# Second layer norm: final multiply and shift divided between GpSimd and VectorE, with new completion semaphores

A Trainium2 kernel in raw Bass, reviewed for correctness before it was run.

## The reference

~~~python
import math
import jax, jax.numpy as jnp
from jax import lax
import numpy as np
D_MODEL = 1024
BATCH = 1
SEQ = 2048
DEPTH = 1
N_MIXERS = 2
ATTN_HEADS = 16
ATTN_KV_HEADS = 2
ATTN_HEAD_DIM = 64
WINDOW = 128
BLOCK = 128
ATTN_QKV_WIDTH = (ATTN_HEADS + 2 * ATTN_KV_HEADS) * ATTN_HEAD_DIM
MLSTM_HEADS = 8
MLSTM_QK_DIM = 64
MLSTM_V_DIM = 128
CHUNK = 64
MLSTM_IN_WIDTH = MLSTM_HEADS * (2 * MLSTM_QK_DIM + 2 * MLSTM_V_DIM) + 2 * MLSTM_HEADS
D_FF = 2816
CONV_WIDTH = 3
PLE_DIM = 256
LN_EPS = 1e-5
ALPHA = (2.0 * DEPTH) ** 0.25
BETA = (8.0 * DEPTH) ** -0.25
kernel_name = "hybrid_swa_sink_mlstm_convffn_deepnorm"
def _n_layers_of(r):
    return (DEPTH - r + N_MIXERS - 1) // N_MIXERS
N_ATTN_LAYERS = _n_layers_of(0)
N_MLSTM_LAYERS = _n_layers_of(1)
def layer_norm(x, g, b):
    xf = x.astype(jnp.float32)
    mu = jnp.mean(xf, axis=-1, keepdims=True)
    var = jnp.mean(jnp.square(xf - mu), axis=-1, keepdims=True)
    y = (xf - mu) * lax.rsqrt(var + LN_EPS)
    return (y * g.astype(jnp.float32) + b.astype(jnp.float32)).astype(x.dtype)
def alibi_slopes(n_heads):
    s = 2.0 ** (-8.0 * np.arange(1, n_heads + 1) / n_heads)
    return jnp.asarray(s, dtype=jnp.float32)
def sliding_window_attention(x, w_qkv, b_qkv, sinks, w_o):
    B, S, _ = x.shape
    H, KVH, HD = ATTN_HEADS, ATTN_KV_HEADS, ATTN_HEAD_DIM
    G = H // KVH
    nb = S // BLOCK
    qkv = x @ w_qkv + b_qkv
    q, k, v = jnp.split(qkv, [H * HD, (H + KVH) * HD], axis=-1)
    q = q.reshape(B, nb, BLOCK, KVH, G, HD)
    k = k.reshape(B, nb, BLOCK, KVH, HD)
    v = v.reshape(B, nb, BLOCK, KVH, HD)
    def with_prev(t):
        prev = jnp.concatenate([jnp.zeros_like(t[:, :1]), t[:, :-1]], axis=1)
        return jnp.concatenate([prev, t], axis=2)
    kb, vb = with_prev(k), with_prev(v)
    scores = jnp.einsum('bnqkgd,bnskd->bkgnqs', q, kb).astype(jnp.float32) * (HD ** -0.5)
    qi = jnp.arange(BLOCK)[:, None]
    sj = jnp.arange(2 * BLOCK)[None, :]
    dist = qi + BLOCK - sj
    blk = jnp.arange(nb)[:, None, None]
    key_pos = (blk - 1) * BLOCK + sj[None]
    valid = (dist >= 0)[None] & (dist < WINDOW)[None] & (key_pos >= 0)
    slopes = alibi_slopes(H).reshape(KVH, G)[None, :, :, None, None, None]
    logits = scores - slopes * dist.astype(jnp.float32)
    logits = jnp.where(valid, logits, -jnp.inf)
    sink = sinks.astype(jnp.float32).reshape(KVH, G)[None, :, :, None, None, None]
    m = jnp.maximum(jnp.max(logits, axis=-1, keepdims=True), sink)
    pexp = jnp.exp(logits - m)
    denom = jnp.sum(pexp, axis=-1, keepdims=True) + jnp.exp(sink - m)
    probs = (pexp / denom).astype(vb.dtype)
    out = jnp.einsum('bkgnqs,bnskd->bnqkgd', probs, vb).reshape(B, S, H * HD)
    return out @ w_o
def mlstm(x, w_in, b_gates, w_out):
    B, S, _ = x.shape
    H, DK, DV, L = MLSTM_HEADS, MLSTM_QK_DIM, MLSTM_V_DIM, CHUNK
    nc = S // L
    proj = x @ w_in
    q, k, v, o, gates = jnp.split(
        proj, [H * DK, 2 * H * DK, 2 * H * DK + H * DV, 2 * H * DK + 2 * H * DV], axis=-1)
    gates = (gates + b_gates).astype(jnp.float32)
    i_pre = gates[..., :H]
    log_f = jax.nn.log_sigmoid(gates[..., H:])
    def to_chunks(t, d):
        return t.reshape(B, nc, L, H, d).transpose(1, 0, 3, 2, 4).astype(jnp.float32)
    def gate_chunks(g):
        return g.reshape(B, nc, L, H).transpose(1, 0, 3, 2)
    qc = to_chunks(q, DK)
    kc = to_chunks(k, DK) * (DK ** -0.5)
    vc = to_chunks(v, DV)
    ic = gate_chunks(i_pre)
    fc = gate_chunks(log_f)
    causal = jnp.tril(jnp.ones((L, L), dtype=bool))
    def step(carry, xs):
        C, n, m = carry
        q_, k_, v_, i_, lf = xs
        b = jnp.cumsum(lf, axis=-1)
        log_inter = b + m[..., None]
        log_intra = b[..., :, None] - b[..., None, :] + i_[..., None, :]
        log_intra = jnp.where(causal, log_intra, -jnp.inf)
        m_t = jnp.maximum(log_inter, jnp.max(log_intra, axis=-1))
        w_inter = jnp.exp(log_inter - m_t)
        w_intra = jnp.exp(log_intra - m_t[..., None])
        qk = jnp.einsum('bhtd,bhsd->bhts', q_, k_) * w_intra
        num = (w_inter[..., None] * jnp.einsum('bhtd,bhde->bhte', q_, C)
               + jnp.einsum('bhts,bhse->bhte', qk, v_))
        den = w_inter * jnp.einsum('bhtd,bhd->bht', q_, n) + jnp.sum(qk, axis=-1)
        h = num / jnp.maximum(jnp.abs(den), jnp.exp(-m_t))[..., None]
        b_L = b[..., -1]
        log_state = b_L[..., None] - b + i_
        m_new = jnp.maximum(b_L + m, jnp.max(log_state, axis=-1))
        decay = jnp.exp(b_L + m - m_new)
        w_s = jnp.exp(log_state - m_new[..., None])
        kw = k_ * w_s[..., None]
        C_new = decay[..., None, None] * C + jnp.einsum('bhsd,bhse->bhde', kw, v_)
        n_new = decay[..., None] * n + jnp.sum(kw, axis=2)
        return (C_new, n_new, m_new), h
    init = (jnp.zeros((B, H, DK, DV), jnp.float32),
            jnp.zeros((B, H, DK), jnp.float32),
            jnp.zeros((B, H), jnp.float32))
    _, hs = lax.scan(step, init, (qc, kc, vc, ic, fc))
    h = hs.transpose(1, 0, 3, 2, 4).reshape(B, S, H * DV).astype(x.dtype)
    h = jax.nn.sigmoid(o) * h
    return h @ w_out
def causal_depthwise_conv(u, w, b):
    y = lax.conv_general_dilated(
        u, w[:, None, :].astype(u.dtype), window_strides=(1,),
        padding=[(CONV_WIDTH - 1, 0)], dimension_numbers=('NWC', 'WIO', 'NWC'),
        feature_group_count=u.shape[-1])
    return y + b
def conv_ffn(x, w_up, conv_w, conv_b, w_down):
    h = x @ w_up
    h = causal_depthwise_conv(h, conv_w, conv_b)
    g, u = jnp.split(h, 2, axis=-1)
    return (jax.nn.gelu(g, approximate=True) * u) @ w_down
def setup_inputs(seed: int = 0) -> dict:
    key = jax.random.key(seed)
    ks = jax.random.split(key, 24)
    nrm = lambda k, shape: jax.random.normal(k, shape, jnp.float32)
    NA, NM = N_ATTN_LAYERS, N_MLSTM_LAYERS
    f_bias = jnp.broadcast_to(jnp.linspace(3.0, 6.0, MLSTM_HEADS, dtype=jnp.float32), (NM, MLSTM_HEADS))
    mlstm_b_gates = jnp.concatenate(
        [0.1 * nrm(ks[8], (NM, MLSTM_HEADS)), f_bias + 0.1 * nrm(ks[9], (NM, MLSTM_HEADS))], axis=-1)
    return {
        "x": nrm(ks[0], (BATCH, SEQ, D_MODEL)),
        "p": nrm(ks[1], (DEPTH, BATCH, SEQ, PLE_DIM)),
        "attn_w_qkv": nrm(ks[2], (NA, D_MODEL, ATTN_QKV_WIDTH)) * D_MODEL ** -0.5,
        "attn_b_qkv": 0.02 * nrm(ks[3], (NA, ATTN_QKV_WIDTH)),
        "attn_sinks": 0.5 * nrm(ks[4], (NA, ATTN_HEADS)),
        "attn_w_o": nrm(ks[5], (NA, ATTN_HEADS * ATTN_HEAD_DIM, D_MODEL)) * (ATTN_HEADS * ATTN_HEAD_DIM) ** -0.5 * BETA,
        "mlstm_w_in": nrm(ks[6], (NM, D_MODEL, MLSTM_IN_WIDTH)) * D_MODEL ** -0.5,
        "mlstm_b_gates": mlstm_b_gates,
        "mlstm_w_out": nrm(ks[7], (NM, MLSTM_HEADS * MLSTM_V_DIM, D_MODEL)) * (MLSTM_HEADS * MLSTM_V_DIM) ** -0.5 * BETA,
        "ln1_g": 1.0 + 0.02 * nrm(ks[10], (DEPTH, D_MODEL)),
        "ln1_b": 0.02 * nrm(ks[11], (DEPTH, D_MODEL)),
        "ffn_w_up": nrm(ks[12], (DEPTH, D_MODEL, 2 * D_FF)) * D_MODEL ** -0.5,
        "ffn_conv_w": nrm(ks[13], (DEPTH, CONV_WIDTH, 2 * D_FF)) * CONV_WIDTH ** -0.5,
        "ffn_conv_b": 0.02 * nrm(ks[14], (DEPTH, 2 * D_FF)),
        "ffn_w_down": nrm(ks[15], (DEPTH, D_FF, D_MODEL)) * D_FF ** -0.5 * BETA,
        "ple_w": nrm(ks[16], (DEPTH, PLE_DIM, D_MODEL)) * PLE_DIM ** -0.5,
        "ple_gate_w": nrm(ks[17], (DEPTH, D_MODEL, D_MODEL)) * D_MODEL ** -0.5,
        "ple_gate_b": 0.02 * nrm(ks[18], (DEPTH, D_MODEL)),
        "ln2_g": 1.0 + 0.02 * nrm(ks[19], (DEPTH, D_MODEL)),
        "ln2_b": 0.02 * nrm(ks[20], (DEPTH, D_MODEL)),
    }
def reference(x, p, attn_w_qkv, attn_b_qkv, attn_sinks, attn_w_o,
              mlstm_w_in, mlstm_b_gates, mlstm_w_out,
              ln1_g, ln1_b, ffn_w_up, ffn_conv_w, ffn_conv_b, ffn_w_down,
              ple_w, ple_gate_w, ple_gate_b, ln2_g, ln2_b):
    for i in range(DEPTH):
        j = i // N_MIXERS
        if i % N_MIXERS == 0:
            mix = sliding_window_attention(x, attn_w_qkv[j], attn_b_qkv[j], attn_sinks[j], attn_w_o[j])
        else:
            mix = mlstm(x, mlstm_w_in[j], mlstm_b_gates[j], mlstm_w_out[j])
        x = layer_norm(ALPHA * x + mix, ln1_g[i], ln1_b[i])
        ple = (p[i] @ ple_w[i]) * jax.nn.sigmoid(x @ ple_gate_w[i] + ple_gate_b[i])
        ffn = conv_ffn(x, ffn_w_up[i], ffn_conv_w[i], ffn_conv_b[i], ffn_w_down[i])
        x = layer_norm(ALPHA * x + ffn + ple, ln2_g[i], ln2_b[i])
    return x
_drawn_inputs = setup_inputs
def setup_inputs(seed=0):
    import zlib
    import numpy as np
    out = dict(_drawn_inputs(seed))
    spreads = {}
    factors = {'attn_b_qkv': 5.879,
     'attn_sinks': 5.822,
     'ln1_g': 2.987,
     'ln1_b': 2.894,
     'ffn_conv_b': 6.984,
     'ple_gate_b': 64.0,
     'ln2_g': 8.07,
     'ln2_b': 8.379}
    for name, (base, spread) in spreads.items():
        noise = np.random.default_rng([zlib.crc32(name.encode()), seed]).standard_normal(out[name].shape)
        drawn = base * np.exp(spread * noise) if base else spread * noise
        out[name] = __import__('jax').numpy.asarray(drawn.astype(out[name].dtype))
    for name, factor in factors.items():
        out[name] = (out[name] * factor).astype(out[name].dtype)
    return out
~~~

## The kernel before

This version passed the check below.

Parts that the change does not touch are left out, as marked.

~~~python
from contextlib import ExitStack
import concourse.bass as bass
from concourse import mybir
F32 = mybir.dt.float32
F32R = mybir.dt.float32r
ALU = mybir.AluOpType
ACT = mybir.ActivationFunctionType
P = 128
SEQ, D = 2048, 1024
HEADS, KV, HD = 16, 2, 64
FF, PLE = 2816, 256
T = 1024
NCH = SEQ // T
TT = T // P
KT = D // P
HALF = 512
PAIRS = HEADS // KV
NF = FF // P
GROUPS = NF // 2
ALPHA = 2.0 ** 0.25
EPS = 1e-5
MASKED = -1e30
U_K, U_V, U_Q, U_O, U_P, U_G, U_F = 0, 1, 2, 10, 18, 20, 28
UNITS = U_F + 3 * NF
RAW_COUNT = (1 + 10 + (UNITS - 12) // 2, 1 + (UNITS - 12) // 2)
def build(nc, x, p, w_qkv, b_qkv, sinks, w_o, ln1_g, ln1_b, w_up, conv_w, conv_b, w_down,
          ple_w, gate_w, gate_b, ln2_g, ln2_b, out):
    x_v = x.rearrange("b (c t p) d -> (b c) p t d", t=TT, p=P)
    p_v = p.rearrange("l b (c t p) d -> (l b c) p t d", t=TT, p=P)
    out_v = out.rearrange("b (c t p) d -> (b c) t p d", t=TT, p=P)
    wqkv_v = w_qkv.rearrange("l (k p) n -> (l p) k n", p=P)
    wo_v = w_o.rearrange("l (two k p) n -> l two p k n", two=KV, p=HD)
    wup_v = w_up.rearrange("l (k p) n -> (l p) k n", p=P)
    wdn_v = w_down.rearrange("l (f p) n -> (l p) f n", p=P)
    wg_v = gate_w.rearrange("l (k p) n -> (l p) k n", p=P)
    wp_v = ple_w.rearrange("l (k p) n -> (l p) k n", p=P)
    with ExitStack() as ctx:
        base = 16512
        ctx.enter_context(nc.sbuf_tensor("arena", [P, (nc.sbuf_usable_end - base) // 4 - 16], F32))
        taken = [base]
        def at(name, shape, dt, offset):
            return nc.alloc_sbuf_tensor_at(name, shape, dt, offset=offset)
        def room(nbytes):
            o = taken[0]
            taken[0] += (nbytes + 31) // 32 * 32
            assert taken[0] <= nc.sbuf_usable_end
            return o
        def small(name, shape, dt=F32):
            n = 4
            for s in shape[1:]:
                n *= s
            return at(name, shape, dt, room(n))
        r1 = room(8 * KT * T)
        xT = [at(f"xT{i}", [P, KT, T], F32R, r1 + 4 * KT * T * i) for i in range(2)]
# ... lines 55 to 65 left out
        g2_b = at("g2_b", [P, D], F32, r2 + 16384)
        b2_b = at("b2_b", [P, D], F32, r2 + 20480)
        gate_bb = at("gate_bb", [P, D], F32, r2 + 24576)
        half_tmp = at("half_tmp", [P, 2, HALF], F32, r2 + 28672)
# ... lines 70 to 114 left out
        mv = small("mv", [P, TT, 2])
        rstd = small("rstd", [P, TT, 1])
        mhalf = small("mhalf", [P, 1])
        ysum = small("ysum", [P, TT, 1])
        nmean = small("nmean", [P, TT, 1])
        ysq = small("ysq", [P, TT, 1])
        ps = [ctx.enter_context(nc.psum_tensor(f"ps{i}", [P, HALF], F32)) for i in range(8)]
        def sem(name):
            return ctx.enter_context(nc.semaphore(name))
        raw_in = [sem("raw_in0"), sem("raw_in1")]
        w_hi, w_lo, rows_done = sem("w_hi"), sem("w_lo"), sem("rows_done")
        waited = sem("waited")
        const_in, const_ok, turned, cols_ok = sem("const_in"), sem("const_ok"), sem("turned"), sem("cols_ok")
        x_in_ok = [sem("x_in_ok0"), sem("x_in_ok1"), sem("x_in_ok2")]
        x_turned, x_hi, x_lo = sem("x_turned"), sem("x_hi"), sem("x_lo")
        k_ps, k_sum, k_hi, k_lo = sem("k_ps"), sem("k_sum"), sem("k_hi"), sem("k_lo")
        v_ps, v_sum, v_turned, v_ok, masks_ok = sem("v_ps"), sem("v_sum"), sem("v_turned"), sem("v_ok"), sem("masks_ok")
        q_ps, q_sum, q_hi, q_lo = sem("q_ps"), sem("q_sum"), sem("q_hi"), sem("q_lo")
        qk_done, logits_ok, sink_arg, exp_done = sem("qk_done"), sem("logits_ok"), sem("sink_arg"), sem("exp_done")
        rden_ok, prob_ok, prob_turned = sem("rden_ok"), sem("prob_ok"), sem("prob_turned")
        probT_ok = [sem("probT_ok0"), sem("probT_ok1")]
        pv_done, o_hi, o_lo, kv_kept = sem("pv_done"), sem("o_hi"), sem("o_lo"), sem("kv_kept")
        y_in, wo_ps, wo_acc, z_ok = sem("y_in"), sem("wo_ps"), sem("wo_acc"), sem("z_ok")
        gate_in, prod_half, act_hi_half, act_half = (sem("gate_in"), sem("prod_half"), sem("act_hi_half"),
                                                     sem("act_half"))
        p_in_ok, p_turned, p_hi, p_lo = sem("p_in_ok"), sem("p_turned"), sem("p_hi"), sem("p_lo")
        ple_ps, ple_ok, ln1_in, ln2_in = sem("ple_ps"), sem("ple_ok"), sem("ln1_in"), sem("ln2_in")
        z_turned, x1_sum, x1_hi, x1_lo, x1_rows = (sem("z_turned"), sem("x1_sum"), sem("x1_hi"),
                                                   sem("x1_lo"), sem("x1_rows"))
        gate_ps, gate_sum, gate_sig, gate_acc = sem("gate_ps"), sem("gate_sum"), sem("gate_sig"), sem("gate_acc")
        ln1_var, ln1_rstd = sem("ln1_var"), sem("ln1_rstd")
        up_ps, h_ok, conv_g, conv_done, gelu_ok = (sem("up_ps"), sem("h_ok"), sem("conv_g"),
                                                   sem("conv_done"), sem("gelu_ok"))
        prod_ok, act_hi, act_lo = sem("prod_ok"), sem("act_hi"), sem("act_lo")
        down_ps, down_acc = sem("down_ps"), sem("down_acc")
        y_done, y_summed, ln2_mean, ln2_sq = sem("y_done"), sem("y_summed"), sem("ln2_mean"), sem("ln2_sq")
        ln2_scaled, ln2_rstd, ln2_ok, ln2_ok_last, stored = (sem("ln2_scaled"), sem("ln2_rstd"), sem("ln2_ok"),
                                                           sem("ln2_ok_last"), sem("stored"))
        CREDIT = {"w_lo": 1, "up_ps": 3, "q_sum": 2, "q_lo": 2, "qk_done": 5, "logits_ok": 1,
                  "pv_done": 2, "o_lo": 2, "act_lo": 1, "h_ok": 4, "conv_done": 1, "down_ps": 1,
                  "down_acc": 4, "stored": 1}
        CR = CREDIT
        def raw_of(u):
            return 0 if u == 0 or 2 <= u <= 11 else (1 if u == 1 else (u + 1) % 2)
        def raw_turn(u):
            if u < 2:
                return 0
            if u <= 11:
                return u - 1
            return 11 + (u - 13) // 2 if raw_of(u) == 0 else 1 + (u - 12) // 2
        def slot_of(u):
            if u < U_O:
                return u % 2
            if u < U_P:
                return (u - U_O) % 4
            if u < U_F:
                return (u - U_P) % 4
            return (0, 1, 0, 1)[u - U_F] if u < U_F + 4 else (0, 1, 2, 3, 0, 1)[(u - U_F - 4) % 6] if u < UNITS - 2 \
                else 2 + u % 2
        def split(slot):
            return wst[slot]
        def as_k(w):
            return w[:, :].rearrange("p (k m) -> p k m", k=KT)
        def as_2(w):
            return w[:, :].rearrange("p (k n) -> p k n", k=2)
        def wait_apart(eng, s, value):
            eng.wait_ge(s, value)
            eng.sem_inc(waited, 1)
        def f32(ap):
            return ap.bitcast(F32)
        block = ctx.enter_context(nc.Block())
        @block.sync
        def _(sp):
# ... lines 188 to 218 left out
            with sp.Fori(0, NCH) as c:
# ... lines 220 to 257 left out
                sp.dma_start(g2_b[:, :], ln2_g[0, :].partition_broadcast(P)).then_inc(ln2_in, 16)
                sp.dma_start(b2_b[:, :], ln2_b[0, :].partition_broadcast(P)).then_inc(ln2_in, 16)
                with sp.Fori(1, GROUPS) as g:
                    n = n0 + U_F + 4 + (g - 1) * 6
# ... lines 262 to 271 left out
        def _(pe):
            pe.sem_inc(up_ps, CR["up_ps"])
            pe.sem_inc(qk_done, CR["qk_done"])
            pe.sem_inc(pv_done, CR["pv_done"])
            pe.sem_inc(down_ps, CR["down_ps"])
            def mm3(o, a, b, start, stop):
                pe.matmul(o, a[0], b[0], start=start, stop=False, skip_group_check=True)
# ... lines 279 to 322 left out
            def pair(c, j, par, q, qk, pv, other=None):
                J = c * PAIRS + j
                w = split((par + 1) % 2)
                for b in range(TT):
# ... lines 327 to 360 left out
                    if pv:
# ... lines 362 to 369 left out
                        last.then_inc(pv_done, 1)
            def rows_part(c, u, lhs, kk, k, tiles, first, last_k, done, before=None):
                w = split(slot_of(u))
                for t in tiles:
# ... lines 374 to 379 left out
                return last
            def rows_unit(c, u, lhs, k0, a, first, last_k, done, before=None, between=None):
                pe.wait_ge(w_lo, c * UNITS + u + 1 + CR["w_lo"])
                for kk in range(2):
# ... lines 384 to 400 left out
            def down(c, g, wl, last_group=False):
# ... lines 402 to 405 left out
                G = (c * GROUPS + g) * 16
# ... lines 407 to 416 left out
            with pe.Fori(0, NCH) as c:
# ... lines 418 to 441 left out
                for i in range(2):
                    rows_unit(c, U_O + i, oT, 2 * i, 1, i == 0, False, wo_ps,
                              lambda t: pe.wait_ge(o_lo, (c + 1) * 2 * PAIRS + CR["o_lo"] - (t < 7)) if i == 0 else None)
                pe.wait_ge(o_lo, (c + 1) * 2 * PAIRS + CR["o_lo"])
                for a in range(2):
                    for i in range(2, 4):
                        rows_unit(c, U_O + i, oT, 2 * i, a, False, i == 3, wo_ps)
                for a in range(2):
                    for i in range(4):
                        rows_unit(c, U_O + 4 + i, oT, 2 * i, a, i == 0, i == 3, wo_ps,
                                  (lambda t: pe.wait_ge(wo_acc, c * 16 + t + 1)) if i == 0 else None)
                    if a == 0:
                        pe.wait_ge(p_in_ok, (c + 1) * 16)
# ... lines 455 to 521 left out
        def _(sc):
# ... lines 523 to 554 left out
            def pair(c, j, par, q, qk, pv):
                J = c * PAIRS + j
# ... lines 557 to 585 left out
            def exps(J, b):
                sc.wait_ge(logits_ok, J * 8 + b + 1 + CR["logits_ok"])
                for h in range(2):
                    sc.activation(logit[:, b, h, :], logit[:, b, h, :], ACT.Exp, bias=negm[:, b, h:h + 1],
                                  scale=-1.0, accum_out=den[:, b, h:h + 1])
                if b % 2 == 1:
                    sc.wait_ge(sink_arg, J * 4 + b // 2 + 1)
                    sc.activation(esink[:, b - 1:b + 1, :], smx[:, b - 1:b + 1, :], ACT.Exp).then_inc(exp_done, 1)
            with sc.Fori(0, NCH) as c:
# ... lines 595 to 616 left out
                sc.wait_ge(kv_kept, c + 1)
                high_of(c, U_O + 2, None)
                high_of(c, U_O + 3, None)
                for i in range(4, 8):
                    high_of(c, U_O + i, rows_used(c, U_O + i - 4))
# ... lines 622 to 649 left out
                def copy_h(F, a):
                    for h in range(2):
                        sc.wait_ge(up_ps, F * 4 + a * 2 + h + 1 + CR["up_ps"])
                        if a == 0 and h == 0:
                            sc.wait_ge(conv_done, F + CR["conv_done"])
                        copy(hb[:, a, 2 + h * HALF:2 + (h + 1) * HALF], ps[2 * a + h][:, :]).then_inc(h_ok, 1)
# ... lines 656 to 662 left out
                def ffn_high(g, i):
                    u = U_F + 4 + i
                    if i in (2, 3):
                        freed = down_used(c * GROUPS + g - 2)
                    else:
                        freed = up_used(c * NF + 2 * g - (1 if i < 2 else 0), i % 2)
                    high(c, u, c * RAW_COUNT[raw_of(u)] + raw_turn(u) + (g - 1) * 3, freed)
                F = c * NF
# ... lines 671 to 683 left out
                def group(g, last):
                    F = c * NF + g * 2
                    ffn_high(g, 2)
                    ffn_high(g, 3)
                    copy_h(F, 0)
                    ffn_high(g, 4)
                    copy_h(F, 1)
                    ffn_high(g, 5)
                    do_gelu(F)
                    do_act(F, 0, c * GROUPS + g)
                    if last:
                        high_of(c, UNITS - 2, None)
                        high_of(c, UNITS - 1, None)
                    copy_h(F + 1, 0)
                    if not last:
                        ffn_high(g + 1, 0)
                        copy_h(F + 1, 1)
                        ffn_high(g + 1, 1)
                        do_gelu(F + 1)
                        do_act(F + 1, 1, c * GROUPS + g)
                    else:
                        do_gelu(F + 1)
                        copy_h(F + 1, 1)
                        for s, ok, done in ((slice(0, HALF), prod_half, act_hi_half), (slice(HALF, T), prod_ok, act_hi)):
                            sc.wait_ge(ok, c + 1 if ok is prod_half else F + 2)
                            copy(act[0][:, 1, s], prod[:, s]).then_inc(done, 1)
                with sc.Fori(1, GROUPS - 1) as g:
                    group(g, False)
                group(GROUPS - 1, True)
                def store(t):
                    if t < TT - 1:
                        sc.wait_ge(ln2_ok, c * (TT - 1) + t + 1)
                    else:
                        sc.wait_ge(ln2_ok_last, c + 1)
                    sc.dma_start(out_v[c, t, :, :], y[:, t, :]).then_inc(stored, 16)
                def squares(t):
                    sc.wait_ge(ln2_mean, c * 8 + t + 1)
                    sc.activation(scrap[:, t % 2, :], y[:, t, :], ACT.Square, bias=nmean[:, t, :],
                                  accum_out=ysq[:, t, :]).then_inc(ln2_sq, 1)
                for t in range(TT):
                    sc.wait_ge(y_done, c * 8 + t + 1)
                    sc.activation(y[:, t, :], y[:, t, :], ACT.Copy, accum_out=ysum[:, t, :]).then_inc(y_summed, 1)
                    if t >= 1:
                        squares(t - 1)
                    if t >= 3:
                        store(t - 3)
                squares(TT - 1)
                for t in range(TT - 3, TT):
                    store(t)
            sc.wait_ge(stored, NCH * TT * 16 + CR["stored"])
        @block.vector
        def _(ve):
            ve.sem_inc(q_sum, CR["q_sum"])
            ve.sem_inc(logits_ok, CR["logits_ok"])
            ve.sem_inc(o_lo, CR["o_lo"])
            ve.sem_inc(conv_done, CR["conv_done"])
            ve.sem_inc(down_acc, CR["down_acc"])
            def own():
                ve.drain()
            def copy(o, i):
                return ve.tensor_copy(o, i)
            ve.memset(first[:, :], MASKED)
            ve.memset(h_tail[:, :, :, :], 0.0)
            for i in range(PAIRS):
                for h in range(2):
                    ve.memset(slopes[:, i, h:h + 1], 2.0 ** (-8.0 * (i + h * PAIRS + 1) / HEADS))
            for i in range(2):
                ve.wait_ge(turned, i + 1)
                for a in range(2):
                    ve.tensor_copy(cw[:, :, :, 2 * i + a].rearrange("p f g -> p g f"),
                                   ps[i][:, 44 * a:44 * a + 44].rearrange("p (g f) -> p g f", g=2)).then_inc(cols_ok, 1 if a else 0) \
                        if a else ve.tensor_copy(cw[:, :, :, 2 * i + a].rearrange("p f g -> p g f"),
                                                 ps[i][:, 44 * a:44 * a + 44].rearrange("p (g f) -> p g f", g=2))
            ve.wait_ge(turned, 3)
            copy(cols[:, :], ps[2][:, 0:26]).then_inc(cols_ok, 1)
            own()
            ve.tensor_scalar(nsink_b[:, :, :], sink_b[:, :, :], -1.0, None, ALU.mult)
            ve.tensor_scalar(bq8[:, :], cols[:, 16:24], HD ** -0.5, None, ALU.mult)
            def q_add(J, j, half):
                m = J * 2 + half
                ve.wait_ge(q_lo, m - 1 + CR["q_lo"])
                ve.wait_ge(q_ps, m + 1)
                ve.tensor_scalar(q_tmp[:, half * HALF:(half + 1) * HALF], ps[2 + half][:, :], HD ** -0.5,
                                 bq8[:, bass.ds(j, 1)], ALU.mult, ALU.add).then_inc(q_sum, 1)
            def out_low(J, j, g):
                ve.wait_ge(o_hi, J * 2 + g + 1)
                ve.tensor_tensor(oT[1][:, j, g * HALF:(g + 1) * HALF], ps[6 + g][:, :],
                                 f32(oT[0][:, j, g * HALF:(g + 1) * HALF]), ALU.subtract).then_inc(o_lo, 1)
            def inverse(J, g):
                s = slice(2 * g, 2 * g + 2)
                ve.wait_ge(exp_done, J * 4 + g + 1)
                ve.tensor_tensor(den[:, s, :], den[:, s, :], esink[:, s, :], ALU.add)
                own()
                ve.reciprocal(rden[:, s, :], den[:, s, :]).then_inc(rden_ok, 1)
            def bias_first(j):
                copy(nslope[:, :], slopes[:, j, :])
                own()
                for h in range(2):
                    ve.scalar_tensor_tensor(bias[:, 0, h, :], negdist[:, :], nslope[:, h:h + 1],
                                            mask[:, 0, :], ALU.mult, ALU.add)
            def bias_rest(j):
                own()
                copy(psink[:, :], sink_b[:, :, j])
                copy(pnsink[:, :], nsink_b[:, :, j])
                for h in range(2):
                    ve.scalar_tensor_tensor(bias[:, 1, h, :], negdist[:, :], nslope[:, h:h + 1],
                                            mask[:, 1, :], ALU.mult, ALU.add)
                own()
            def pair(c, j, par, q, qk, pv, pv2):
                J = c * PAIRS + j
                for b in range(TT):
                    slot = b % 2
                    if pv and slot == 0:
                        ve.wait_ge(prob_turned, (J - 1) * 8 + b + 1)
                        ve.wait_ge(pv_done, (J - 1) * 8 + b - 1 + CR["pv_done"])
                        copy(probT[:, 0, :, :, :].rearrange("p a h q -> p (a h q)"), ps[4][:, :]).then_inc(probT_ok[0], 1)
                    if pv and b == 4:
                        out_low(J - 1, j - 1, 0)
                    if qk:
                        wait_apart(ve, qk_done, J * 8 + b + 1 + CR["qk_done"])
                        for h in range(2):
                            last = ve.tensor_tensor_reduce(logit[:, b, h, :], ps[h][:, 0:2 * P],
                                                           bias[:, min(b, 1), h, :], -1.0, pnsink[:, h:h + 1],
                                                           ALU.add, ALU.min, negm[:, b, h:h + 1])
                        last.then_inc(logits_ok, 1)
                    if b == 0 and qk:
                        q_add(J, j, 1)
                    if pv2 and b == 0:
                        out_low(J - 2, j - 2, 1)
                    if b == 4 and q:
                        q_add(J + 1, j + 1, 0)
                    if b == 2 and q:
                        bias_first(j + 1)
                    if pv and b == 1:
                        inverse(J - 1, 3)
                    if qk and b % 2 == 1:
                        if b > 1:
                            inverse(J, b // 2 - 1)
                        else:
                            own()
                        ve.tensor_tensor(smx[:, b - 1:b + 1, :], negm[:, b - 1:b + 1, :],
                                         psink[:, :].unsqueeze(1).to_broadcast([P, 2, 2]), ALU.add).then_inc(sink_arg, 1)
                if q:
                    bias_rest(j + 1)
            def ln_stats(c, t):
                for h in range(2):
                    ve.bn_stats(stats[:, t % 2, h, :], y[:, t, h * HALF:(h + 1) * HALF])
                own()
                return ve.bn_aggr(mv[:, t, :], stats[:, t % 2, :, :])
            def conv_taps(a, o, n):
                ve.tensor_scalar(conv[:, a, o:o + n], hb[:, a, o + 2:o + n + 2], cwt[:, a, 2:3], cwt[:, a, 3:4],
                                 ALU.mult, ALU.add)
                for w in (1, 0):
                    own()
                    last = ve.scalar_tensor_tensor(conv[:, a, o:o + n], hb[:, a, o + w:o + n + w], cwt[:, a, w:w + 1],
                                                   conv[:, a, o:o + n], ALU.mult, ALU.add)
                return last
            def ffn_tile_last(c, F):
                copy(cwt[:, :, :], cw[:, NF - 1, :, :])
# ... lines 843 to 846 left out
                for h in range(2):
# ... lines 848 to 851 left out
                    if h == 0:
                        ve.wait_ge(gelu_ok, F + 1)
                        ve.wait_ge(act_lo, F + CR["act_lo"])
                    ve.tensor_tensor(prod[:, s], gelu[:, s], conv[:, 1, s], ALU.mult).then_inc(prod_ok if h else prod_half, 1)
                    if h:
                        copy(h_tail[:, NF - 1, :, :], hb[:, :, T:T + 2]).then_inc(conv_done, 1)
# ... lines 858 to 860 left out
                    ve.tensor_tensor(act[1][:, 1, s], prod[:, s], f32(act[0][:, 1, s]),
                                     ALU.subtract).then_inc(act_lo if h else act_half, 1)
            def ffn_tile(c, f, F, between):
                copy(cwt[:, :, :], cw[:, f, :, :])
# ... lines 865 to 876 left out
                ve.wait_ge(act_lo, F + CR["act_lo"])
                ve.tensor_tensor(prod[:, :], gelu[:, :], conv[:, 1, :], ALU.mult).then_inc(prod_ok, 1)
                between(2, 16)
            with ve.Fori(0, NCH) as c:
# ... lines 881 to 886 left out
                for h in range(2):
                    s = slice(h * HALF, (h + 1) * HALF)
                    ve.wait_ge(k_ps, c * 2 + h + 1)
                    ve.tensor_scalar(k_tmp[:, s], ps[2 + h][:, :], cols[:, 24:25], None, ALU.add).then_inc(k_sum, 1)
                for h in range(2):
                    s = slice(h * HALF, (h + 1) * HALF)
# ... lines 893 to 895 left out
                for h in range(2):
                    ve.wait_ge(v_ps, c * 2 + h + 1)
                    ve.tensor_scalar(v_tmp[:, h * HALF:(h + 1) * HALF], ps[4 + h][:, :], cols[:, 25:26], None,
                                     ALU.add).then_inc(v_sum, 1)
                wait_apart(ve, masks_ok, (c + 1) * 5)
                pair(c, -1, 1, True, False, False, False)
# ... lines 902 to 915 left out
                def residual(n):
                    h, t = n // 8, n % 8
                    s = slice(h * HALF, (h + 1) * HALF)
                    ve.wait_ge(wo_ps, c * 16 + n + 1)
                    ve.scalar_tensor_tensor(y[:, t, s], y[:, t, s], ALPHA, ps[t][:, :], ALU.mult,
                                            ALU.add).then_inc(wo_acc, 1)
                def norm(t):
                    ve.wait_ge(ln1_rstd, c * 8 + t + 1)
                    ve.tensor_scalar(y[:, t, :], y[:, t, :], mv[:, t, 0:1], rstd[:, t, :],
                                     ALU.subtract, ALU.mult).then_inc(z_ok, 1)
                def norms(a):
                    for t in range(4 * a, 4 * a + 4):
# ... lines 928 to 933 left out
                for n in range(4):
# ... lines 935 to 937 left out
                    ve.tensor_tensor(pT[1][:, k, s], ps[n][:, :], f32(pT[0][:, k, s]), ALU.subtract).then_inc(p_lo, 1)
                own()
                norms(0)
                for n in range(12, 16):
                    residual(n)
                own()
                norms(1)
                def x1_add(n):
# ... lines 946 to 948 left out
                    ve.tensor_scalar(half_tmp[:, n % 2, :], ps[4 + n % 4][:, :], cols[:, n % 8:n % 8 + 1],
                                     cols[:, 8 + n % 8:9 + n % 8], ALU.mult, ALU.add).then_inc(x1_sum, 1)
                x1_add(0)
                for n in range(16):
# ... lines 953 to 960 left out
                for h in range(2):
                    s = slice(h * HALF, (h + 1) * HALF)
                    for a in range(2):
                        tiles = range(4 * a, 4 * a + 4)
                        for t in tiles:
                            ve.wait_ge(gate_ps, c * 16 + h * 8 + t + 1)
                            ve.tensor_tensor(gate[:, t, :], ps[t][:, :], gate_bb[:, s], ALU.add).then_inc(gate_sum, 1)
                        for t in tiles:
                            ve.wait_ge(gate_sig, c * 16 + h * 8 + t + 1)
                            ve.tensor_tensor(gate[:, t, :], gate[:, t, :], ple[:, t, s], ALU.mult)
                        own()
                        for t in tiles:
                            ve.wait_ge(x1_rows, c * 8 + t + 1)
                            ve.scalar_tensor_tensor(y[:, t, s], y[:, t, s], ALPHA, gate[:, t, :],
                                                    ALU.mult, ALU.add).then_inc(gate_acc, 1)
                        own()
                def nothing(a, b):
                    pass
                def down_add(g):
                    def some(a, b):
                        for n in range(a, b):
                            t, h = n // 2, n % 2
                            s = slice(h * HALF, (h + 1) * HALF)
                            ve.wait_ge(down_ps, (c * GROUPS + g) * 16 + n + 1 + CR["down_ps"])
                            ve.tensor_tensor(y[:, t, s], y[:, t, s], ps[4 + n % 4][:, :], ALU.add).then_inc(down_acc, 1)
                    return some
                ffn_tile(c, 0, c * NF, nothing)
                ffn_tile(c, 1, c * NF + 1, nothing)
                with ve.Fori(1, GROUPS - 1) as g:
                    ffn_tile(c, g * 2, c * NF + g * 2, down_add(g - 1))
                    ffn_tile(c, g * 2 + 1, c * NF + g * 2 + 1, nothing)
                ffn_tile(c, NF - 2, (c + 1) * NF - 2, down_add(GROUPS - 2))
                ffn_tile_last(c, (c + 1) * NF - 1)
                wait_apart(ve, ln2_in, (c + 1) * 32)
                last_add = down_add(GROUPS - 1)
                def scale(t):
                    ve.wait_ge(ln2_sq, c * 8 + t + 1)
                    ve.scalar_tensor_tensor(y[:, t, :], y[:, t, :], nmean[:, t, :], g2_b[:, :],
                                            ALU.add, ALU.mult).then_inc(ln2_scaled, 1)
                for t in range(TT):
                    last_add(2 * t, 2 * t + 2)
                    own()
                    ve.sem_inc(y_done, 1)
                    if t >= 2:
                        scale(t - 2)
                scale(TT - 2)
                scale(TT - 1)
                own()
                ve.wait_ge(ln2_rstd, c + 1)
                ve.scalar_tensor_tensor(y[:, TT - 1, :], y[:, TT - 1, :], rstd[:, TT - 1, :], b2_b[:, :],
                                        ALU.mult, ALU.add).then_inc(ln2_ok_last, 1)
        @block.gpsimd
        def _(gp):
            gp.sem_inc(w_lo, CR["w_lo"])
            gp.sem_inc(q_lo, CR["q_lo"])
            gp.sem_inc(act_lo, CR["act_lo"])
            gp.memset(mhalf[:, :], -0.5)
            gp.memset(ident[:, :], 0.0).then_inc(const_ok, 1)
            for i in range(2):
                gp.memset(f32(kT[i][:, 0:P]), 0.0)
            gp.memset(v[:, 0, :], 0.0).then_inc(const_ok, 1)
            gp.wait_ge(const_ok, 2)
            gp.affine_select(out=ident[:, :], in_=ident[:, :], compare_op=ALU.not_equal, fill=1.0, base=0,
                             pattern=[[-1, P]], channel_multiplier=1).then_inc(const_ok, 1)
            def low_of(c, u):
                r, w = raw_of(u), split(slot_of(u))
                gp.wait_ge(w_hi, c * UNITS + u + 1)
                gp.tensor_tensor(w[1][:, :], raw[r][:, :], f32(w[0][:, :]), ALU.subtract).then_inc(w_lo, 1)
            def q_low(J, half):
                s = slice(half * HALF, (half + 1) * HALF)
                gp.wait_ge(q_hi, J * 2 + half + 1)
                gp.tensor_tensor(qT[1][:, s], q_tmp[:, s], f32(qT[0][:, s]), ALU.subtract).then_inc(q_lo, 1)
            def inverse_deviation(c, t, var_ok):
                wait_apart(gp, var_ok, c * 8 + t + 1)
                gp.tensor_scalar(rstd[:, t, :], mv[:, t, 1:2], EPS, None, ALU.add)
                gp.drain()
                return gp.tensor_tensor(rstd[:, t, :], rstd[:, t, :], mhalf[:, :], ALU.pow)
            def normalise(J, g):
                gp.wait_ge(rden_ok, J * 4 + g + 1)
                for b in (2 * g, 2 * g + 1):
                    gp.tensor_tensor(logit[:, b, :, :], logit[:, b, :, :],
                                     rden[:, b, :].unsqueeze(2).to_broadcast([P, 2, 2 * P]), ALU.mult).then_inc(prob_ok, 1)
            def pair(c, j, par, q, qk, pv):
                J = c * PAIRS + j
# ... lines 1045 to 1058 left out
            with gp.Fori(0, NCH) as c:
                for u in (U_K, U_V):
                    low_of(c, u)
                gp.wait_ge(cols_ok, 3)
                wait_apart(gp, stored, c * TT * 16 + CR["stored"])
                gp.iota(negdist[:, :], pattern=[[1, 2 * P]], base=-P, channel_multiplier=-1,
                        allow_small_or_imprecise_dtypes=True).then_inc(masks_ok, 1)
# ... lines 1066 to 1072 left out
                wait_apart(gp, masks_ok, c * 5 + 4)
                gp.tensor_scalar(mask[:, 0, 0:P], mask[:, 0, 0:P], first[:, :], None, ALU.add).then_inc(masks_ok, 1)
                for u in (U_Q, U_Q + 1):
                    low_of(c, u)
# ... lines 1077 to 1094 left out
                for t in range(TT):
                    if t % 4 == 0:
                        gp.wait_ge(z_turned, c * 16 + 2 * t + 8)
                    gp.tensor_tensor(y[:, t, :], y[:, t, :], g1_b[:, :], ALU.mult)
                    gp.drain()
                    gp.tensor_tensor(y[:, t, :], y[:, t, :], b1_b[:, :], ALU.add).then_inc(x1_rows, 1)
                    if t >= 4:
                        low_of(c, U_G + t)
# ... lines 1103 to 1111 left out
                    gp.tensor_tensor(w[1][:, :], raw[raw_of(u)][:, :], f32(w[0][:, :]), ALU.subtract).then_inc(w_lo, 1)
                F = c * NF
                low_of(c, U_F + 2)
                low_of(c, U_F + 3)
                act_low(F, 0)
                ffn_low(1, 0)
                ffn_low(1, 1)
                act_low(F + 1, 1)
                def group(g, last):
                    F = c * NF + g * 2
                    for i in range(2, 6):
                        ffn_low(g, i)
                    act_low(F, 0)
                    if last:
                        low_of(c, UNITS - 2)
                        low_of(c, UNITS - 1)
                    else:
                        ffn_low(g + 1, 0)
                        ffn_low(g + 1, 1)
                        act_low(F + 1, 1)
                with gp.Fori(1, GROUPS - 1) as g:
                    group(g, False)
                group(GROUPS - 1, True)
                def mean(t):
                    wait_apart(gp, y_summed, c * 8 + t + 1)
                    gp.tensor_scalar(nmean[:, t, :], ysum[:, t, :], -1.0 / D, None, ALU.mult).then_inc(ln2_mean, 1)
                def deviation(t):
                    wait_apart(gp, ln2_sq, c * 8 + t + 1)
                    gp.tensor_scalar(rstd[:, t, :], ysq[:, t, :], 1.0 / D, EPS, ALU.mult, ALU.add)
                    gp.drain()
                    return gp.tensor_tensor(rstd[:, t, :], rstd[:, t, :], mhalf[:, :], ALU.pow)
                def shift(t):
                    wait_apart(gp, ln2_scaled, c * 8 + t + 1)
                    gp.tensor_scalar(y[:, t, :], y[:, t, :], rstd[:, t, :], None, ALU.mult)
                    gp.drain()
                    gp.tensor_tensor(y[:, t, :], y[:, t, :], b2_b[:, :], ALU.add).then_inc(ln2_ok, 1)
                for t in range(TT):
                    mean(t)
                    if t >= 1:
                        deviation(t - 1)
                        gp.drain()
                    if t >= 2:
                        shift(t - 2)
                deviation(TT - 1).then_inc(ln2_rstd, 1)
                shift(TT - 2)
_INS = ["x", "p", "attn_w_qkv", "attn_b_qkv", "attn_sinks", "attn_w_o", "ln1_g", "ln1_b", "ffn_w_up", "ffn_conv_w",
        "ffn_conv_b", "ffn_w_down", "ple_w", "ple_gate_w", "ple_gate_b", "ln2_g", "ln2_b"]
def kernel(**inputs):
    import numpy as np
    import concourse.bacc as bacc
    from concourse.bass_utils import run_bass_kernel_spmd
    nc = bacc.Bacc("TRN2", target_bir_lowering=False, num_devices=1)
    arrays, args = {}, []
    for name in _INS:
        a = np.ascontiguousarray(inputs[name])
        arrays[f"in_{name}"] = a
        args.append(nc.dram_tensor(f"in_{name}", a.shape, mybir.dt.from_np(a.dtype), kind="ExternalInput").ap())
    args.append(nc.dram_tensor("result", (1, SEQ, D), F32, kind="ExternalOutput").ap())
    build(nc, *args)
    r = run_bass_kernel_spmd(nc, [arrays], core_ids=[0])
    return r.results[0]["result"]
~~~

## The change

The tail of each chunk normalises eight row tiles. Before the change, GpSimd applied the final `rstd` multiply and `b2_b` add for seven of them. Now VectorE finishes tiles 2, 4, 5, 6 and 7 with one fused `scalar_tensor_tensor` each, and GpSimd keeps tiles 0, 1 and 3. GpSimd's two instructions per tile are spread over successive loop steps and ordered by semaphores (`ln2_rstd`, `ln2_part`) instead of drains, so that it spends less time stalled. ScalarE's stores wait on a separate counter for each finishing engine.

~~~diff
--- before.py
+++ after.py
@@ -19,8 +19,10 @@
 GROUPS = NF // 2
 ALPHA = 2.0 ** 0.25
 EPS = 1e-5
 MASKED = -1e30
+LN2_POOL = (0, 1, 3)
+LN2_DVE = tuple(t for t in range(TT) if t not in LN2_POOL)
 U_K, U_V, U_Q, U_O, U_P, U_G, U_F = 0, 1, 2, 10, 18, 20, 28
 UNITS = U_F + 3 * NF
 RAW_COUNT = (1 + 10 + (UNITS - 12) // 2, 1 + (UNITS - 12) // 2)
 def build(nc, x, p, w_qkv, b_qkv, sinks, w_o, ln1_g, ln1_b, w_up, conv_w, conv_b, w_down,
@@ -147,10 +149,10 @@
                                                    sem("conv_done"), sem("gelu_ok"))
         prod_ok, act_hi, act_lo = sem("prod_ok"), sem("act_hi"), sem("act_lo")
         down_ps, down_acc = sem("down_ps"), sem("down_acc")
         y_done, y_summed, ln2_mean, ln2_sq = sem("y_done"), sem("y_summed"), sem("ln2_mean"), sem("ln2_sq")
-        ln2_scaled, ln2_rstd, ln2_ok, ln2_ok_last, stored = (sem("ln2_scaled"), sem("ln2_rstd"), sem("ln2_ok"),
-                                                           sem("ln2_ok_last"), sem("stored"))
+        ln2_scaled, ln2_rstd, ln2_part = sem("ln2_scaled"), sem("ln2_rstd"), sem("ln2_part")
+        ln2_ok_pool, ln2_ok_dve, stored = sem("ln2_ok_pool"), sem("ln2_ok_dve"), sem("stored")
         CREDIT = {"w_lo": 1, "up_ps": 3, "q_sum": 2, "q_lo": 2, "qk_done": 5, "logits_ok": 1,
                   "pv_done": 2, "o_lo": 2, "act_lo": 1, "h_ok": 4, "conv_done": 1, "down_ps": 1,
                   "down_acc": 4, "stored": 1}
         CR = CREDIT
@@ -710,12 +712,10 @@
                 with sc.Fori(1, GROUPS - 1) as g:
                     group(g, False)
                 group(GROUPS - 1, True)
                 def store(t):
-                    if t < TT - 1:
-                        sc.wait_ge(ln2_ok, c * (TT - 1) + t + 1)
-                    else:
-                        sc.wait_ge(ln2_ok_last, c + 1)
+                    ok, tiles = (ln2_ok_pool, LN2_POOL) if t in LN2_POOL else (ln2_ok_dve, LN2_DVE)
+                    sc.wait_ge(ok, c * len(tiles) + tiles.index(t) + 1)
                     sc.dma_start(out_v[c, t, :, :], y[:, t, :]).then_inc(stored, 16)
                 def squares(t):
                     sc.wait_ge(ln2_mean, c * 8 + t + 1)
                     sc.activation(scrap[:, t % 2, :], y[:, t, :], ACT.Square, bias=nmean[:, t, :],
@@ -996,20 +996,22 @@
                 def scale(t):
                     ve.wait_ge(ln2_sq, c * 8 + t + 1)
                     ve.scalar_tensor_tensor(y[:, t, :], y[:, t, :], nmean[:, t, :], g2_b[:, :],
                                             ALU.add, ALU.mult).then_inc(ln2_scaled, 1)
-                for t in range(TT):
-                    last_add(2 * t, 2 * t + 2)
+                def finish(t):
+                    ve.wait_ge(ln2_rstd, c * 8 + t + 1)
+                    ve.scalar_tensor_tensor(y[:, t, :], y[:, t, :], rstd[:, t, :], b2_b[:, :],
+                                            ALU.mult, ALU.add).then_inc(ln2_ok_dve, 1)
+                for t in range(TT + 3):
+                    if t < TT:
+                        last_add(2 * t, 2 * t + 2)
                     own()
-                    ve.sem_inc(y_done, 1)
-                    if t >= 2:
+                    if t < TT:
+                        ve.sem_inc(y_done, 1)
+                    if t - 3 in LN2_DVE:
+                        finish(t - 3)
+                    if 2 <= t < TT + 2:
                         scale(t - 2)
-                scale(TT - 2)
-                scale(TT - 1)
-                own()
-                ve.wait_ge(ln2_rstd, c + 1)
-                ve.scalar_tensor_tensor(y[:, TT - 1, :], y[:, TT - 1, :], rstd[:, TT - 1, :], b2_b[:, :],
-                                        ALU.mult, ALU.add).then_inc(ln2_ok_last, 1)
         @block.gpsimd
         def _(gp):
             gp.sem_inc(w_lo, CR["w_lo"])
             gp.sem_inc(q_lo, CR["q_lo"])
@@ -1138,23 +1140,27 @@
                 def deviation(t):
                     wait_apart(gp, ln2_sq, c * 8 + t + 1)
                     gp.tensor_scalar(rstd[:, t, :], ysq[:, t, :], 1.0 / D, EPS, ALU.mult, ALU.add)
                     gp.drain()
-                    return gp.tensor_tensor(rstd[:, t, :], rstd[:, t, :], mhalf[:, :], ALU.pow)
+                    gp.tensor_tensor(rstd[:, t, :], rstd[:, t, :], mhalf[:, :], ALU.pow).then_inc(ln2_rstd, 1)
+                def times_rstd(t):
+                    wait_apart(gp, ln2_scaled, c * 8 + t + 1)
+                    wait_apart(gp, ln2_rstd, c * 8 + t + 1)
+                    gp.tensor_scalar(y[:, t, :], y[:, t, :], rstd[:, t, :], None, ALU.mult).then_inc(ln2_part, 1)
                 def shift(t):
-                    wait_apart(gp, ln2_scaled, c * 8 + t + 1)
-                    gp.tensor_scalar(y[:, t, :], y[:, t, :], rstd[:, t, :], None, ALU.mult)
-                    gp.drain()
-                    gp.tensor_tensor(y[:, t, :], y[:, t, :], b2_b[:, :], ALU.add).then_inc(ln2_ok, 1)
+                    gp.wait_ge(ln2_part, c * len(LN2_POOL) + LN2_POOL.index(t) + 1)
+                    gp.tensor_tensor(y[:, t, :], y[:, t, :], b2_b[:, :], ALU.add).then_inc(ln2_ok_pool, 1)
+                steps = [(f, t) for t in LN2_POOL for f in (times_rstd, shift)]
                 for t in range(TT):
                     mean(t)
+                    if t >= 2 and steps:
+                        step, tile = steps.pop(0)
+                        step(tile)
                     if t >= 1:
                         deviation(t - 1)
-                        gp.drain()
-                    if t >= 2:
-                        shift(t - 2)
-                deviation(TT - 1).then_inc(ln2_rstd, 1)
-                shift(TT - 2)
+                deviation(TT - 1)
+                for step, tile in steps:
+                    step(tile)
 _INS = ["x", "p", "attn_w_qkv", "attn_b_qkv", "attn_sinks", "attn_w_o", "ln1_g", "ln1_b", "ffn_w_up", "ffn_conv_w",
         "ffn_conv_b", "ffn_w_down", "ple_w", "ple_gate_w", "ple_gate_b", "ln2_g", "ln2_b"]
 def kernel(**inputs):
     import numpy as np
~~~

## The check

The check is the build for the chip, then a run in the instruction-level simulator with its race detector on. The run must end, and the outputs must be finite and agree with the reference within bounds. The ways it can end:

A. it passes
B. a data race: two accesses to the same memory (SBUF, PSUM or DRAM) that nothing orders, a PSUM bank conflict among them
C. a semaphore race: a wait that different increments can meet, or an increment or clear that is not ordered with a wait and can change what the wait sees
D. deadlock or hang: instructions wait on each other for ever, whether the build finds the cycle, the simulator stops, or the run times out
E. NaN or inf turns up in an output or on the way
F. wrong values: finite, but they differ from the reference by more than the check allows
G. a read of memory that was never written or still holds another tile's data, or an access out of bounds
H. the build refuses the kernel: no space, an operand or instruction that the hardware rules do not allow, or a check of the builder such as low-precision accumulation
I. the chip stops the program with an error

## The review, before the run

**Cross-engine order in the tail (highest risk).** The ScalarE loop is unchanged. At step t it waits for `y_done`, runs the Copy that increments `y_summed`, runs `squares(t - 1)`, and then `if t >= 3: store(t - 3)`. The wait inside `store` precedes everything later on that engine. The Trainium skill's "TensorE: Matmul & The Clock Gate" page calls ScalarE strict FIFO.

In the old GpSimd loop, `shift(t - 2)` ran at step t. Tile t-3 was therefore finished at GpSimd step t-1, before ScalarE asked for it.

The new loop pops one entry of `steps` per trip, starting at t = 2 and after `mean(t)`:
- t=2: `mean(2)`, `times_rstd(0)`, `deviation(1)`
- t=3: `mean(3)`, `shift(0)`, `deviation(2)`
- t=4: `mean(4)`, `times_rstd(1)`, `deviation(3)`
- t=5: `mean(5)`, `shift(1)`, `deviation(4)`
- t=6: `mean(6)`, `times_rstd(3)`, `deviation(5)`
- t=7: `mean(7)`, `shift(3)`, `deviation(6)`

The stores, with c = 0:
- `store(0)`, ScalarE step 3, needs `ln2_ok_pool` >= 1. That comes from `shift(0)` after `mean(3)`. `mean(3)` needs `y_summed` >= 4, which ScalarE step 3 gives before its store. Safe.
- `store(1)`, ScalarE step 4, needs `ln2_ok_pool` >= 2, from `shift(1)`. That sits behind `mean(5)`, whose `wait_apart(gp, y_summed, c * 8 + t + 1)` needs 6. The sixth increment is the Copy of ScalarE step 5, queued behind `store(1)`.

This is a cycle. ScalarE waits for `ln2_ok_pool` = 2 with the value at 1, while GpSimd waits for `y_summed` = 6 with the value at 5. `ln2_ok_pool` has no `CREDIT` entry and only `shift` increments it. VectorE then stops in `scale(4)` at `ln2_sq` >= 5, because `squares(4)` also belongs to ScalarE step 5. Nothing can release any of the three, and this happens in the first chunk.

Tile 3 has the same shape. `store(3)` at ScalarE step 6 needs `shift(3)`, which follows `mean(7)` and so needs ScalarE step 7.

**VectorE finishing tiles.** `finish(2)` runs at VectorE step 5 and needs `ln2_rstd` >= 3, from `deviation(2)` at GpSimd step 3. It does not depend on the blocked steps. `scale(t)` is issued at step t+2 and `finish(t)` at step t+3 after `own()`, so the same-engine read of y after its write is drained. `store(2)` at ScalarE step 5 would be met by that `finish`.

**GpSimd data order.** `times_rstd` waits for both `ln2_scaled` and `ln2_rstd`, which replaces the removed drain after the pow. `shift` waits on `ln2_part`, which orders the in-place read of y. `deviation` still drains between its two instructions.

**Counts per chunk.** `ln2_rstd` gains 8, `ln2_part` 3, `ln2_ok_pool` 3, `ln2_ok_dve` 5 and `ln2_scaled` 8. The wait bases are c*8, c*3, c*3, c*5 and c*8, so they agree. Each counter is incremented by one engine, in tile order.

**Buffers and reuse.** `b2_b` reaches VectorE through `ln2_in` and GpSimd through `ln2_scaled`. Each tile of y has one finisher, and its store waits on that finisher's counter. The `stored` credit and its uses are untouched.

**Shapes, numerics and build.** `finish` has the operand form of the old last-tile instruction. The arithmetic is still (y - mean) * g * rstd + b. One more semaphore is allocated in total, and the new names are defined before use.

**Least trust:** the position of `shift(1)` after `mean(5)`, against `store(1)` at ScalarE step 4.

Chances: A 3%, B 2%, C 2%, D 91%, E 0.5%, F 0.5%, G 0.5%, H 0.5%, I 0%.
Forecast: D.

## The result

The version deadlocked.

~~~text
DeadlockException: Deadlock detected!
simulate(): machine quiescent with 6 timeline(s) still parked — deadlock:
  core 0 I-172: parked on SemWait { wait: SyncWait { sync_type: semaphore, id: 103, ant_name: Some("w_lo"), wait_mode: sem_ge_reg, wait_value: None, wait_reg: Some("SP_tmp_169") }, receive_overhead_ns: 0 }
  core 0 I-6940: parked on SemWait { wait: SyncWait { sync_type: semaphore, id: 182, ant_name: Some("ln2_sq"), wait_mode: sem_ge_reg, wait_value: None, wait_reg: Some("DVE_tmp_6047") }, receive_overhead_ns: 7 }
  core 0 I-6942: parked on DeviceAcquire { device: Engine { engine: DVE, component: WAIT_STAGE }, role: OTHER, parts: DeviceParts { mask: 65535, mode: 0 } }
  core 0 I-7548: parked on SemWait { wait: SyncWait { sync_type: semaphore, id: 180, ant_name: Some("y_summed"), wait_mode: sem_ge_reg, wait_value: None, wait_reg: Some("Pool_tmp_7187") }, receive_overhead_ns: 8 }
  core 0 I-7633: parked on SemWait { wait: SyncWait { sync_type: semaphore, id: 178, ant_name: Some("down_acc"), wait_mode: sem_ge_reg, wait_value: None, wait_reg: Some("PE_tmp_501") }, receive_overhead_ns: 12 }
  core 0 I-7761: parked on SemWait { wait: SyncWait { sync_type: semaphore, id: 186, ant_name: Some("ln2_ok_pool"), wait_mode: sem_ge_reg, wait_value: None, wait_reg: Some("Activation_tmp_5060") }, receive_overhead_ns: 4 }
  Core 0: PL waits for ACT, ACT waits for PL.
  The program has branches, so an instruction said to be still to come may never run.
  Core 0: PL is stuck at I-7548 (EventSemaphore, just before kernel.py:1139): y_summed (Sem180) is 5 and must be >= 6. ACT I-5025 (Activation, kernel.py:725) adds 1 on each pass of its loop, and ACT is stuck in that loop at I-7761; 7 more instructions would add to it.
  Core 0: ACT is stuck at I-7761 (FusedRegOps, just before kernel.py:718): ln2_ok_pool (Sem186) is 1 and must be >= 2. PL I-7528 (TensorTensor, kernel.py:1151) adds 1 on each pass of its loop, and PL is stuck in that loop at I-7548; 2 more instructions would add to it.
  Core 0: SP is stuck at I-172 (EventSemaphore, just before kernel.py:200): w_lo (Sem103) is 95 and must be >= 96. PL I-6994 (TensorTensor, kernel.py:1030) adds 1 on each pass of its loop, and PL is stuck in that loop at I-7548; 41 more instructions would add to it.
  Core 0: DVE is stuck at I-6940 (TensorScalarPtr, kernel.py:998): ln2_sq (Sem182) is 4 and must be >= 5. ACT I-5031 (Activation, kernel.py:721) adds 1 on each pass of its loop, and ACT is stuck in that loop at I-7761; 7 more instructions would add to it.
[cut]
~~~

## The repair

A later version passed the same check. Against the failing version:

~~~diff
--- before.py
+++ after.py
@@ -14,19 +14,19 @@
 TT = T // P
 KT = D // P
 HALF = 512
 PAIRS = HEADS // KV
 NF = FF // P
 GROUPS = NF // 2
 ALPHA = 2.0 ** 0.25
 EPS = 1e-5
 MASKED = -1e30
-LN2_POOL = (0, 1, 3)
+LN2_POOL = (0, 2, 4)
 LN2_DVE = tuple(t for t in range(TT) if t not in LN2_POOL)
 U_K, U_V, U_Q, U_O, U_P, U_G, U_F = 0, 1, 2, 10, 18, 20, 28
 UNITS = U_F + 3 * NF
 RAW_COUNT = (1 + 10 + (UNITS - 12) // 2, 1 + (UNITS - 12) // 2)
 def build(nc, x, p, w_qkv, b_qkv, sinks, w_o, ln1_g, ln1_b, w_up, conv_w, conv_b, w_down,
           ple_w, gate_w, gate_b, ln2_g, ln2_b, out):
     x_v = x.rearrange("b (c t p) d -> (b c) p t d", t=TT, p=P)
     p_v = p.rearrange("l b (c t p) d -> (l b c) p t d", t=TT, p=P)
     out_v = out.rearrange("b (c t p) d -> (b c) t p d", t=TT, p=P)
~~~

## Why

**The fault.** `LN2_POOL = (0, 1, 3)` and the one-entry-per-trip pop in the GpSimd loop finish tiles 1 and 3 later than the ScalarE loop demands them.

**Code order on ScalarE.** Step t of its tail loop runs the Copy that increments `y_summed`, then `squares(t - 1)`, then `store(t - 3)`. Step 4 is therefore Copy of tile 4, `squares(3)`, `store(1)`. The Copy of tile 5 comes only after the wait inside `store(1)`.

**Code order on GpSimd.** Step t starts with `mean(t)`, which waits for `y_summed` >= t+1 in the first chunk. From t = 2 it pops one entry of `steps`. The list is `times_rstd(0)`, `shift(0)`, `times_rstd(1)`, `shift(1)`, `times_rstd(3)`, `shift(3)`. So `shift(1)` is popped at step 5, after `mean(5)`.

**The cycle.**
- ScalarE holds the Copy of tile 5 behind `store(1)`. That store waits for `ln2_ok_pool` >= 2, which `shift(1)` gives.
- GpSimd holds `shift(1)` behind `mean(5)`. That waits for `y_summed` >= 6, which the Copy of tile 5 gives.

The tool prints this pair: "y_summed (Sem180) is 5 and must be >= 6" and "ln2_ok_pool (Sem186) is 1 and must be >= 2".

**The other parked engines.**
- VectorE has reached `scale(4)`, which needs `ln2_sq` >= 5. `squares(4)` belongs to ScalarE step 5, so the value stays at 4, as printed.
- SP waits for `w_lo` 96 with 95 present. 95 is the credit of 1 plus `UNITS` = 28 + 66 = 94, so all of the first chunk's low parts are done. The next increment belongs to the second chunk, behind the stuck tail. This also places the fault in the first chunk.
- PE waits on `down_acc`, which VectorE increments. The numbers for PE are cut off.

None of these three is part of the two-engine cycle that the tool names.

**The repair.** The only changed line is `LN2_POOL = (0, 2, 4)`. `LN2_DVE` follows from it and becomes (1, 3, 5, 6, 7). The k-th GpSimd tile (from 0) has its `shift` at GpSimd step 2k+3. ScalarE asks for tile i at step i+3, after its own Copy for that step. No store's wait runs ahead of the Copy that its `shift` needs if 2k+3 <= i+3, that is i >= 2k. Tiles 1 and 3, at k = 1 and 2, broke this. Tiles 2 and 4 meet it exactly:
- `shift(2)` at GpSimd step 5 needs the Copy of ScalarE step 5, which precedes `store(2)`.
- `shift(4)` at step 7 needs the Copy of step 7, which precedes `store(4)`.

Tiles 1 and 3 now go to VectorE. `finish(1)` runs at VectorE step 4 and needs `deviation(1)` from GpSimd step 2. `finish(3)` runs at step 6 and needs `deviation(3)` from step 4. Neither needs a ScalarE step beyond the one whose store waits for it.

There is also an upper bound. `times_rstd` of the k-th tile is popped at step 2k+2 and needs `deviation` of that tile, which GpSimd issues at step i+1, after that step's pop. So i must be at most 2k. With this loop the three tiles must be exactly 0, 2 and 4. This bound is read from the code and not run.

The edit removes the cycle; it does not merely silence the check. No synchronisation line changed.

**Not settled.** The evidence does not show whether the new split is faster than the original. Since the failing run stopped at tile 1, the second cycle, `store(3)` against `mean(7)`, was never reached and rests on counting alone.

## On a chip

It would hang on the chip too: ScalarE and GpSimd each wait for a semaphore increment that stands behind the other's wait in program order, whatever the timing. This rests on the code's order, the tool message, and the Trainium skill's page "Debugging Trainium Hangs", which lists unsatisfiable semaphore waits as a cause of kernel hangs; no chip run is shown.

## The review in hindsight

The review was right, in letter and in cause. The deciding step was to list GpSimd's trips with the popped entry beside each `mean(t)` and set that list against the ScalarE step that issues each store. That gave "ScalarE waits for `ln2_ok_pool` = 2 with the value at 1, while GpSimd waits for `y_summed` = 6 with the value at 5", and the tool printed those same four values.

It also predicted VectorE's stop, "`scale(4)` at `ln2_sq` >= 5", which the tool confirmed.

The count check in the review, increments against wait bases per chunk, came out clean and was correct. It could not have found this fault, because every increment exists in the code and only its position is wrong.

The review checked `store(0)` and found it safe by the same method. Comparing that with `store(1)` shows that the finishing step advances by two GpSimd steps for each entry of `LN2_POOL`, while the stores advance by the tile number.

## What to carry to other kernels

When work on one engine is spread over later loop trips, write out the trip at which each piece now finishes and the trip at which every in-order consumer demands it. Matching totals of increments and waits do not exclude a deadlock: each increment must also be reachable without passing a wait that can be met only once that increment has arrived. Where a list of tiles sets the schedule, derive the tile numbers that the loop can serve; here two entries per tile and one pop per trip made tiles 0, 2 and 4 work where 0, 1 and 3 hung.
